# A change to a kernel

A Trainium2 kernel in raw Bass. Each change is traced through the code before it is run; then its result is given, and at the end why.

## The inputs

From the reference program:

~~~python
D_MODEL = 1024
BATCH = 1
SEQ = 512
DEPTH = 2
DEC_BATCH = 8
DEC_SEQ = 8
PAST_LEN = 512
PAGE_SIZE = 128
HEAD_DIM = 64
NSA_HEADS = D_MODEL // (2 * HEAD_DIM)
NSA_KV = 2
NSA_QPG = NSA_HEADS // NSA_KV
NSA_WIDTH = NSA_HEADS * HEAD_DIM
NSA_KV_WIDTH = NSA_KV * HEAD_DIM
CMP_LEN = 32
CMP_STRIDE = 16
CMP_HIDDEN = 2 * HEAD_DIM
SEL_LEN = 64
N_SELECT = 16
WINDOW = 512
NSA_CHUNK = 64
FORCE_SCORE = 1e9
RWKV_HEADS = D_MODEL // (2 * HEAD_DIM)
RWKV_WIDTH = RWKV_HEADS * HEAD_DIM
DECAY_LORA = 64
AAA_LORA = 64
GATE_LORA = 128
RWKV_PROJ = 3 * RWKV_WIDTH + DECAY_LORA + AAA_LORA + GATE_LORA
NSA_PROJ = NSA_WIDTH + 6 * NSA_KV_WIDTH + 3 * NSA_HEADS
EVEN_PROJ = NSA_PROJ + RWKV_PROJ
MIX_WIDTH = NSA_WIDTH + RWKV_WIDTH
CONV_WIDTH = D_MODEL
CONV_K = 3
D_FF = ((8 * D_MODEL // 3 + 255) // 256) * 256
FFN_CONV_K = 3
NUM_BUCKETS = 32
MAX_DISTANCE = 128
N_EVEN = (DEPTH + 1) // 2
N_ODD = DEPTH // 2
RMS_EPS = 1e-6
GN_EPS = 64e-5
~~~

The reference program's inputs, by name, type and shape:

~~~text
x_prompt: float32 [1, 512, 1024]
x_sample: float32 [8, 8, 1024]
cache_cmp_kv: float32 [40, 1, 128, 2, 2, 64]
cache_slc_kv: float32 [40, 1, 128, 2, 2, 64]
cache_win_kv: float32 [8, 1, 512, 2, 2, 64]
state_rwkv_wkv: float32 [8, 1, 8, 64, 64]
state_rwkv_shift: float32 [8, 1, 1792]
state_conv: float32 [8, 1, 2, 1024]
state_ffn_conv: float32 [8, 2, 2, 2816]
page_table: int32 [8, 4]
norm_mix: float32 [2, 1024]
norm_ffn: float32 [2, 1024]
rel_bias: float32 [32, 8]
w_in_even: float32 [1, 1024, 3096]
w_out_even: float32 [1, 1024, 1024]
q_norm: float32 [1, 64]
k_norm: float32 [1, 3, 64]
phi_pe: float32 [1, 2, 32, 64]
phi_w1: float32 [1, 2, 32, 64, 128]
phi_w2: float32 [1, 2, 128, 64]
rwkv_mu: float32 [1, 1792]
rwkv_w0: float32 [1, 512]
rwkv_w2: float32 [1, 64, 512]
rwkv_a0: float32 [1, 512]
rwkv_a2: float32 [1, 64, 512]
rwkv_g2: float32 [1, 128, 512]
rwkv_kk: float32 [1, 512]
rwkv_ka: float32 [1, 512]
rwkv_rk: float32 [1, 8, 64]
rwkv_ln_w: float32 [1, 512]
rwkv_ln_b: float32 [1, 512]
w_in_odd: float32 [1, 1024, 3072]
conv_w: float32 [1, 3, 1024]
w_out_odd: float32 [1, 1024, 1024]
ffn_up: float32 [2, 1024, 5632]
ffn_conv: float32 [2, 3, 2816]
ffn_down: float32 [2, 2816, 1024]
~~~

## The kernel

This version passes the check below. Parts that the changes do not touch are left out, as marked.

~~~python
import concourse.bass as bass
from concourse import mybir
import numpy as np
import math
from contextlib import ExitStack
F32 = mybir.dt.float32
F32R = mybir.dt.float32r
I32 = mybir.dt.int32
ALU = mybir.AluOpType
ACT = mybir.ActivationFunctionType
AX = mybir.AxisListType
D = 1024
KT = D // 128
TP = 512
NB, TS = 8, 8
NS = NB * TS
T = TP + NS
# ... lines 18 to 22 left out
NH = 8
W_NSA = 1304
W_RW = 1792
RT = W_RW // 128
SLAB = 2048
# ... lines 28 to 34 left out
RVL = 1168
RV0 = 638
BTW = 1040
V_MIX, V_FFN, V_CONV, V_MU, V_W0, V_A0, V_KK, V_KA, V_RK, V_LNW, V_LNB, V_ROWS = 0, 16, 32, 56, 70, 74, 78, 82, 86, 90, 94, 98
def tables():
    dist = RV0 - np.arange(RVL)
# ... lines 41 to 45 left out
    masked = np.broadcast_to(np.where(dist >= 0, 0.0, NEG).astype(np.float32)[None, :], (NH, RVL)).copy()
# ... lines 47 to 65 left out
    return dict(onehot=onehot, masked=masked, masks=masks, keep=keep, seqmask=seq, headones=head, headsum=hsum,
                headback=hback, ident2=eye[:, :64] + eye[:, 64:], center=eye - head / 64,
                ident=eye, flip=eye[::-1].copy(), wmask=wmask)
class Chain:
    def __init__(self, sem):
        self.sem, self.n, self.loop = sem, 0, None
# ... lines 72 to 87 left out
def build(nc, a, o, k):
# ... lines 89 to 91 left out
    def at(name, shape, dt, offset):
        names[0] += 1
        return nc.alloc_sbuf_tensor_at(f"{name}_{names[0]}", shape, dt, offset=offset)
# ... lines 95 to 101 left out
    def sem(name):
        if name not in sems:
            sems[name] = nc.alloc_semaphore(name)
        return sems[name]
# ... lines 106 to 111 left out
    with ctx:
# ... lines 113 to 117 left out
        ident = fixed("ident", [128, 128])
# ... lines 119 to 137 left out
        ps = ctx.enter_context(nc.psum_tensor("ps", [128, 8, 512], F32))
        rv_dram = nc.dram_tensor("rv", (NH, RVL), F32, kind="Internal").ap()
        gate_dram = nc.dram_tensor("gates", (NS, 24), F32, kind="Internal").ap()
        w_in, w_out = a["w_in_even"][0], a["w_out_even"][0]
        w_in_odd, w_out_odd = a["w_in_odd"][0], a["w_out_odd"][0]
        def cols(w, kt0, kts, c0, width):
            return w.rearrange("(t p) n -> p t n", p=128)[:, kt0:kt0 + kts, bass.ds(c0, width)]
# ... lines 145 to 221 left out
        def products(pe, st, p, q, m, bank, xs, xhi, xlo, ready=None, between=None):
# ... lines 223 to 227 left out
            for j in range(W // 128):
                if between is not None and j == 1:
                    between(pe)
                for t in range(st["kts"]):
# ... lines 232 to 234 left out
                    for n, (w, x) in enumerate(((whi, xhi), (whi, xlo), (wlo, xhi))):
# ... lines 236 to 343 left out
        def residual_out(st, hhi, hlo, first):
# ... lines 345 to 354 left out
            def sync(sp):
# ... lines 356 to 358 left out
                for lo, hi in ((0, 4), (4, 7), (7, 8)):
# ... lines 360 to 362 left out
                    sp.dma_start(ys[:, 128 * lo:128 * hi], yt[0:NS, 4, 128 * lo:128 * hi]).then_inc(y_out, 16)
# ... lines 364 to 370 left out
            def scalar(act):
                def taken(f):
                    b = pair_of(f)
                    act.wait_ge(yt_ps, f + 1)
                    for m, n in enumerate(slots(f)):
                        r = new_states[n][1]
                        act.copy(rows[n][0:r, :], ps[0:r, b + 1, 128 * m + 128:128 * m + 256])
                    act.copy(yt[0:NS, 4, 128 * f:128 * f + 128], ps[0:NS, b + 1, 0:128]).then_inc(yt_a, 1)
# ... lines 379 to 387 left out
            def tensor(pe):
                def rows_of(f):
# ... lines 390 to 394 left out
                    for m, n in enumerate(slots(f)):
                        pe.transpose(ps[0:new_states[n][1], b + 1, 128 * m + 128:128 * m + 256], new_states[n][0], ident[:, :])
                    pe.transpose(ps[0:NS, b + 1, 0:128], xT[:, f, TP:T], ident[:, :])
                    for t in range(4):
                        last = pe.transpose(ps[:, b, 128 * t:128 * t + 128], xT[:, f, 128 * t:128 * t + 128], ident[:, :])
# ... lines 400 to 681 left out
        def even_mixer():
            reg = Region(R)
            hhi, hlo = reg.take("h_hi", [128, KT, TPAD], F32R), reg.take("h_lo", [128, KT, TPAD], F32R)
            MIX = reg.at
            mixf = reg.take("mixf", [128, KT, T])
            ZQ = reg.at
            zq = reg.take("zq", [128, 5, W_NSA])
            E0 = reg.at
            def products_tok(pe, st, p, q, m, before=None):
# ... lines 691 to 696 left out
                for tok in range(5):
                    out = ps[:, 4 * (q % 2) + tok // 2, 256 * (tok % 2):256 * (tok % 2) + W]
                    if before is not None:
                        before(tok)
                    for t in range(KT):
                        if g == 0 and tok == 0 and t == 0:
                            pe.wait_ge(w0_lo, 1)
                        if g == 0 and tok == 0 and t == KT // 2:
                            pe.wait_ge(w_lo_ready, 1)
                        for n, (w, x) in enumerate(((whi, hhi), (whi, hlo), (wlo, hhi))):
                            last = pe.matmul(out, x[:, t, 128 * tok:128 * tok + 128], w[slot][:, t * W:t * W + W],
                                             start=(t == 0 and n == 0), stop=(t == KT - 1 and n == 2))
                last.then_inc(slab_done, 1)
            def take_tok(dve, st, p, q, m, c0):
                g = st["base"] + p * m + q
                W, b = min(st["width"], W_NSA - c0), 4 * (q % 2)
                dve.wait_ge(slab_done, g + 1)
                dve.tensor_copy(zq[:, 0:4, bass.ds(c0, W)].rearrange("p (b u) c -> p b u c", u=2),
                                ps[:, b:b + 2, :].rearrange("p b (u c) -> p b u c", u=2)[:, :, :, 0:W])
                dve.tensor_copy(zq[:, 4, bass.ds(c0, W)], ps[:, b + 2, 0:W]).then_inc(banks_free[q % 2], 1)
            w_slots = nc.sbuf_base + (-nc.sbuf_base) % 64
            RAW0, WHI0, WHI1, WLO0, WLO1 = (w_slots + 4 * SLAB * n for n in (0, 2, 3, 4, 5))
            assert st_rw["base"] == 6
            r = Region(E0)
            kcT = r.take("kcT", [128, 288])
            vc = r.take("vc", [128, 3, 128])
            gs = r.take("gate_s", [128, 4, 3])
            gp = r.take("gate_p", [128, 5, 24])
            gpr = r.take("gate_prompt_rev", [128, 4, 24])
            qbd = r.take("qbd", [128, NB, 64])
            kNew = [r.take("k_new", [128, NS]) for _ in range(2)]
            pt = r.take("pt", [1, 32], I32)
            EQ = r.at
# ... lines 730 to 745 stand in the diff
                    [[kw_mv[part][g][:, 32:] for g in range(2)] for part in range(2)]]
            rm = Region(MIX + 4 * 4 * T + 4 * 4 * (32 + TP))
            flip = rm.take("flip", [128, 128])
            assert rm.at <= MIX + 4 * KT * T
            rm = Region(MIX)
            hid = rm.take("hid", [128, 2, 288])
            kcn = rm.take("kcn", [128, 3, 128])
            pe_rows = rm.take("pe_rows", [16, 2, 128])
            gains = rm.take("gains", [128, 3, HD])
            w2 = rm.take("phi_w2", [128, 2, HD])
            gain_c = rm.take("gain_c", [128, HD])
            peT = rm.take("peT", [128, 2, 16])
            relb = rm.take("rel_bias", [NBK, NH])
            pe_bias = rm.take("pe_bias", [128, 2])
            kcs = rm.take("kcs", [128, 3, 2])
            assert rm.at <= MIX + 4 * 4 * T
            r = Region(TB)
            onehot, masked = r.take("onehot", [NBK, RVL]), r.take("masked", [NH, RVL])
            r = Region(TB)
            qsq = r.take("q_sq", [128, 5, 8, HD])
            rv = r.take("rv_sb", [NH, RVL])
# ... lines 767 to 772 left out
            hf = [at("hf", [128, 4, 128], F32, MIX + 4 * 4 * T + 2048 * n) for n in range(4)]
            rm = Region(MIX)
            gain_row, gain0 = rm.take("gain_row", [KT, 128]), rm.take("gain_mix", [128, KT])
            xss, xrs = rm.take("x_sum_sq", [128, 5]), rm.take("x_rstd", [128, 5])
            assert rm.at <= MIX + 2304
# ... lines 778 to 781 left out
            jobs = [(rows[0], V_ROWS, vec[:, :]), (rows[1], 66, ffnw[:, 0, :, :]), (rows[2], 66, ffnw[:, 1, :, :]),
                    (rows[3], 128, convst[:, :, :, :])]
            for l in range(2):
                for n in range(4):
                    jobs.append((rows_st[l][n], 88, ffnst[:, l, 2 * n:2 * n + 2, :, :]))
            widths = (128, 128, 128, 128, NS)
            job_place = lambda n: ps[:, (3, 7)[(n // 4) % 2], 128 * (n % 4):128 * (n % 4) + jobs[n][1]]
            x_in = [sem(f"x_in{t}") for t in range(5)]
            ident_in, gain_in, gain_ps, gain_sb, cleared = (sem(x) for x in ("ident_in", "gain_in", "gain_ps", "gain_sb", "cleared"))
            w0_hi, w0_lo, sqrt_table = sem("w0_hi"), sem("w0_lo"), sem("sqrt_table")
            HALF0 = KT // 2 * NSA_W
            xt_ps, xt_sb, ss_ready, ss_taken, std_ready, rs_ready, xs_ready = (sem(x) for x in (
                "xt_ps", "xt_sb", "x_sq_ready", "x_sq_taken", "x_std_ready", "x_rstd_ready", "x_scaled_ready"))
            hx_ps, hf_ready, h_hi_ready, h_lo_ready = sem("hx_ps"), sem("hf_ready"), sem("h_hi_ready"), sem("h_lo_ready")
# ... lines 796 to 802 stand in the diff
            n_pool = a["cache_cmp_kv"].shape[0]
            seg_a, seg_d, kc_copied = sem("seg_act"), sem("seg_dve"), sem("kc_copied")
            pt_in, cmp_ready = sem("pt_in"), sem("cmp_ready")
            kc_taken, vc_done, kc_sq, kc_ms = sem("kc_taken"), sem("vc_done"), sem("kc_sq"), sem("kc_ms")
            n_in, n_sq, n_ms, n_std, n_done, g_sig, q_t, q_ev, q_lo = (sem(x) for x in ("n_in", "n_sq", "n_ms", "n_std", "n_done", "g_sig", "q_t", "q_ev", "q_lo"))
            zq_taken, q_ev2, gpr_ps, gpr_sb = sem("zq_taken"), sem("q_ev2"), sem("gpr_ps"), sem("gpr_sb")
            gate_out, gate_in, slc_out, rel_in = sem("gate_out"), sem("gate_in"), sem("slc_out"), sem("rel_in")
            rv_ps, rv_sb, rv_out = sem("rv_ps"), sem("rv_ready"), sem("rv_out")
            raw_out = sem("raw_out")
            rows_of = (128, 128, 32)
            def load_pages(sp, st):
                for b in range(16):
                    page = sp.value_load(pt[0:1, 16 * st + b:16 * st + b + 1], min_val=0, max_val=n_pool - 1)
                    src = a["cache_cmp_kv"][bass.ds(page, 1), 0].rearrange("o (m j) k g d -> (o m) j (k g d)", j=16)
                    sp.dma_start(S[st][8 * b:8 * b + 8, :, :], src).then_inc(s_in[st], 16)
            def regroup(copy, eng, n, g, done):
                kv, st = n // 3, n % 3
                rws = rows_of[st]
                if st < 2:
                    eng.wait_ge(s_in[st], 256)
                    src = S[st][0:rws, :, 128 * kv + 64 * g:128 * kv + 64 * g + 64]
                else:
                    eng.wait_ge(s2_in[kv], 16)
                    src = S2[kv][:, :, 64 * g:64 * g + 64]
                if n >= 1:
# ... lines 828 to 834 stand in the diff
                    sp.dma_start(dst_s[b], zq[TS * b:TS * b + TS, 4, c0:c0 + 256]).then_inc(s, 16)
            def head_view(gi):
                c0, nh, s0, _ = heads[gi]
                return zq[:, :, c0:c0 + 64 * nh].rearrange("p t (h d) -> p t h d", d=HD), (qsq if gi == 0 else ksq), nh, s0
            def head_squares(act, gi):
                z, sq, nh, s0 = head_view(gi)
                act.wait_ge(zq_taken, (3, 5, 6)[gi])
                if gi == 0:
                    act.wait_ge(rv_sb, 4)
                if gi == 2:
                    act.wait_ge(n_ms, 2)
                act.activation(sq[:, :, :, :], z, ACT.Square).then_inc(n_sq, 1)
            def head_root(act, gi):
                z, sq, nh, s0 = head_view(gi)
# ... lines 849 to 855 left out
            def head_scale(dve, gi):
# ... lines 857 to 863 left out
                if gi == 0:
# ... lines 865 to 867 left out
                    last.then_inc(n_done, 1)
                else:
                    dve.tensor_tensor(z, z, gb, ALU.mult).then_inc(n_done, 1)
            with nc.Block() as block:
                @block.sync
                def _(sp):
                    sp.dma_start(ident[:, :], k["ident"]).then_inc(ident_in, 16)
                    for t in range(4):
                        sp.dma_start(xin[t][:, :], a["x_prompt"][0, 128 * t:128 * t + 128, :]).then_inc(x_in[t], 16)
                    sp.dma_start(xin[4][0:NS, :], a["x_sample"].rearrange("b t d -> (b t) d")).then_inc(x_in[4], 16)
# ... lines 878 to 910 left out
                    def bcast(dst, src, off, n):
                        sp.dma_start(dst, bass.AP(src.tensor, off, [[0, 128], [1, n]])).then_inc(n_in, 16)
# ... lines 913 to 916 left out
                    for kv in range(2):
                        sp.dma_start(w2[:, kv, :], a["phi_w2"][0, kv]).then_inc(c_in, 16)
                        sp.dma_start(pe_rows[:, kv, :], a["phi_pe"][0, kv].rearrange("(i j) d -> i (j d)", j=2)).then_inc(c_in, 16)
                    sp.dma_start(gain_c[:, :], bass.AP(a["k_norm"].tensor, a["k_norm"].offset, [[0, 128], [1, HD]])).then_inc(c_in, 16)
# ... lines 921 to 924 left out
                    sp.dma_start(rv_dram, rv[:, :]).then_inc(rv_out, 16)
# ... lines 926 to 999 left out
                def _(pe):
                    pe.wait_ge(ident_in, 16)
                    def halves_of(n, src, done):
                        t, c, w = n // 2, n % 2, widths[n // 2]
                        for q in range(4):
                            last = pe.transpose(ps[:, 4 + n % 4, 128 * q:128 * q + w], src[t][0:w, (4 * c + q) * 128:(4 * c + q + 1) * 128], ident[0:w, 0:w])
# ... lines 1006 to 1013 left out
                    pe.transpose(ps[:, 3, 0:KT], gain_row[:, :], ident[0:KT, 0:KT]).then_inc(gain_ps, 1)
# ... lines 1015 to 1024 left out
                    def token_tile(tok):
                        if tok == 0:
                            scaled_tile(0)
                        if tok < 4:
                            scaled_tile(tok + 1)
                        pe.wait_ge(h_lo_ready, 2 * tok + 2)
                    def table_rows(lo, hi):
                        pe.wait_ge(small_in, 16 * (11 + 2 + 1 + 16))
                        for n in range(lo, hi):
                            if n >= 8:
                                pe.wait_ge(small_ev, 4)
                            pe.transpose(job_place(n), jobs[n][0][:, :], ident[0:jobs[n][1], 0:jobs[n][1]]).then_inc(small_t, 1)
# ... lines 1037 to 1055 left out
                def _(dve):
# ... lines 1057 to 1105 left out
                    def taken(st, p, q, c0):
                        take_tok(dve, st, p, q, 2, c0)
# ... lines 1108 to 1126 left out
                    head_scale(dve, 1)
                    taken(st_nsa, 2, 1, 5 * NSA_W)
            with nc.Block() as block:
                @block.sync
                def _(sp):
                    sp.wait_ge(raw_out, 16 * 9)
                    for kv in range(2):
                        src = o["cmp_p"][0, 0, :, kv].rearrange("(m j) g d -> m j (g d)", j=16)
                        sp.dma_start(S2[kv][:, :, :], src).then_inc(s2_in[kv], 16)
                    sp.wait_ge(g_sig, 1)
                    sp.dma_start(gate_dram, gp[0:NS, 4, :]).then_inc(gate_out, 16)
                    sp.wait_ge(gate_out, 16)
                    for grp in range(4):
# ... lines 1140 to 1152 stand in the diff
                    for kv in range(2):
                        pe.transpose(ps[:, 7, 16 * kv:16 * kv + 16], pe_rows[:, kv, :], ident[0:16, 0:16]).then_inc(peb_ps, 1)
                    def q_of(tok, hh, rws):
                        return qsq[0:rws, tok, 2 * hh:2 * hh + 2, :].rearrange("p g d -> p (g d)")
                    for hh in range(4):
                        for tok in range(4):
                            last = pe.matmul(ps[:, hh, 128 * tok:128 * tok + 128], q_of(tok, hh, 128), flip[:, :], start=True, stop=True)
                        last.then_inc(q_t, 1)
                    for hh in range(4):
                        last = pe.transpose(ps[:, 4, 64 * hh:64 * hh + 64], q_of(4, hh, NS), ident[0:NS, 0:NS])
                    last.then_inc(q_t, 1)
                    pe.wait_ge(g_sig, 1)
                    pe.matmul(ps[:, 6, 384:480], flip[:, :], gp[:, 0:4, :].rearrange("p t n -> p (t n)"), start=True, stop=True).then_inc(gpr_ps, 1)
                    def segments(n):
                        rws = rows_of[n % 3]
                        for u in range(4):
                            e, gg, j0 = 4 * n + u, u // 2, 4 * (u % 2)
                            if gg == 0:
                                pe.wait_ge(seg_a, n + 1)
                            else:
                                pe.wait_ge(seg_d, n + 1)
                            if e < 4:
                                pe.wait_ge(q_lo, e + 1)
                            elif e % 2 == 0:
                                pe.wait_ge(ev_d, (e - 4) // 2 + 1)
                            else:
                                pe.wait_ge(ev_a, (e - 4) // 2 + 1)
                            for jj in range(4):
# ... lines 1181 to 1198 stand in the diff
                        pe.wait_ge(hid_ready, 2 * (kv + 1))
                        if kv == 0:
                            pe.wait_ge(gpr_sb, 1)
                        else:
                            pe.wait_ge(kc_taken, 1)
                        for nt in range(3):
                            for gg in range(2):
                                rws = rows_of[nt]
                                last = pe.matmul(ps[0:rws, 6, 128 * nt + 64 * gg:128 * nt + 64 * gg + 64],
                                                 hid[:, gg, 128 * nt:128 * nt + rws], w2[:, kv, :], start=True, stop=True)
                        last.then_inc(c_done, 1)
                    segments(0)
                    segments(1)
                    segments(2)
                    hidden(0)
                    segments(3)
                    outputs(0)
                    segments(4)
                    pe.wait_ge(kc_ready, 2)
                    for nt in range(3):
                        rws = rows_of[nt]
                        last = pe.transpose(ps[:, 7, 128 + 128 * nt:128 + 128 * nt + rws], kcn[0:rws, nt, :], ident[0:rws, 0:rws])
# ... lines 1221 to 1234 stand in the diff
                    act.activation(gp[:, :, :], zq[:, :, 1280:1304], ACT.Sigmoid).then_inc(g_sig, 1)
                    head_squares(act, 2)
                    act.wait_ge(peb_ps, 2)
                    act.copy(peT[:, :, :], ps[:, 7, 0:32].rearrange("p (a b) -> p a b", a=2)).then_inc(peb_ready, 1)
                    regroup(act.copy, act, 0, 0, seg_a)
                    for n in range(4):
                        act.wait_ge(q_t, n + 1)
                        for g in range(2):
                            last = act.copy(q_st[g][0:64, n, :], ps[64 * g:64 * g + 64, n, :])
                        last.then_inc(q_ev, 1)
                    head_root(act, 2)
                    def taken(n, u):
                        e, gg, j0, rws = 4 * n + u, u // 2, 4 * (u % 2), rows_of[n % 3]
                        act.wait_ge(seg_t, e + 1)
                        if n == 3:
                            act.wait_ge(hid_done, 2)
                        act.copy(KTc[:, gg, j0:j0 + 4, 128 * (n % 3):128 * (n % 3) + rws],
                                 ps[:, e % 4, :].rearrange("p (j n) -> p j n", j=4)[:, :, 0:rws]).then_inc(ev_a, 1)
                    def hidden(kv):
                        act.wait_ge(hid_done, 2 * kv + 1)
                        act.copy(pe_bias[:, kv:kv + 1], ps[:, 4, 288:289]).then_inc(act_chain.sem, 1)
                        act_chain.n += 1
                        act.wait_ge(act_chain.sem, act_chain.n)
                        for gg in range(2):
                            act.wait_ge(hid_done, 2 * kv + gg + 1)
                            if kv == 1:
                                act.wait_ge(c_done, 1)
                            act.activation(hid[:, gg, :], ps[:, 4 + gg, 0:288], ACT.Gelu_apprx_tanh, bias=pe_bias[:, kv:kv + 1]).then_inc(hid_ready, 1)
                    for n in range(6):
                        taken(n, 1)
                        if n == 2:
                            taken(n, 3)
                            regroup(act.copy, act, 3, 0, seg_a)
                            hidden(0)
                            continue
                        if n < 5:
                            regroup(act.copy, act, n + 1, 0, seg_a)
                        taken(n, 3)
                        if n == 3:
                            act.wait_ge(c_done, 1)
                            act.activation(kcn[:, 0:2, :], ps[:, 6, 0:256].rearrange("p (a b) -> p a b", a=2), ACT.Square)
                            act.activation(kcn[0:32, 2, :], ps[0:32, 6, 256:384], ACT.Square).then_inc(kc_sq, 1)
# ... lines 1277 to 1284 stand in the diff
                            for half in range(2):
                                last = act.copy(k_mv[n][0][g][64 * half:64 * half + 64, :], ps[64 * g:64 * g + 64, n, :])
                        last.then_inc(q_ev, 1)
# ... lines 1288 to 1293 stand in the diff
                @block.vector
                def _(dve):
                    def position_column(kv):
                        dve.tensor_copy(KTc[:, 0, :, 288:290], peT[:, kv, :].rearrange("p (h i) -> p i h", h=2))
                    dve.memset(qbd[:, :, :], 0.0)
                    dve.memset(KTc[:, 1, 7, 288:290], 0.0)
                    regroup(dve.tensor_copy, dve, 0, 1, seg_d)
                    head_sums(dve, 2)
                    dve.wait_ge(gpr_ps, 1)
                    dve.tensor_copy(flat(gpr[:, :, :]), ps[:, 6, 384:480]).then_inc(gpr_sb, 1)
                    for n in range(4):
                        dve.wait_ge(q_ev, n + 1)
                        for g in range(2):
                            last = dve.tensor_tensor(q_st[g][64:128, n, :], ps[64 * g:64 * g + 64, n, :], q_st[g][0:64, n, :].bitcast(F32), ALU.subtract)
                        last.then_inc(q_lo, 1)
                    dve.wait_ge(q_t, 5)
# ... lines 1310 to 1315 left out
                    dve.memset(KTc[:, 1, 0:7, 288:290], 0.0)
                    head_scale(dve, 2)
                    def taken(n, u):
                        e, gg, j0, rws = 4 * n + u, u // 2, 4 * (u % 2), rows_of[n % 3]
                        dve.wait_ge(seg_t, e + 1)
                        if n == 3:
                            dve.wait_ge(hid_done, 2)
                            if u == 0:
                                position_column(1)
                        dve.tensor_copy(KTc[:, gg, j0:j0 + 4, 128 * (n % 3):128 * (n % 3) + rws],
                                        ps[:, e % 4, :].rearrange("p (j n) -> p j n", j=4)[:, :, 0:rws]).then_inc(ev_d, 1)
                    for n in range(6):
                        taken(n, 0)
                        taken(n, 2)
                        if n < 5:
                            regroup(dve.tensor_copy, dve, n + 1, 1, seg_d)
# ... lines 1332 to 1340 left out
                            def scaled(rr, lo, hi):
                                nn = hi - lo
                                out = kcn[0:rr, lo:hi, :].rearrange("p n (g d) -> p (n g) d", g=2)
                                src = ps[0:rr, 6, 128 * lo:128 * hi].rearrange("p (n d) -> p n d", d=HD)
                                fac = kcs[0:rr, lo:hi, :].rearrange("p n (g o) -> p (n g) o", o=1).to_broadcast([rr, 2 * nn, HD])
                                dve_chain(dve, dve.tensor_tensor(out, src, fac, ALU.mult))
                                gn = gain_c[0:rr, :].rearrange("p (o d) -> p o d", o=1).to_broadcast([rr, 2 * nn, HD])
                                return dve.tensor_tensor(out, out, gn, ALU.mult)
                            scaled(128, 0, 2).then_inc(kc_ready, 1)
                            scaled(32, 2, 3).then_inc(kc_ready, 1)
                            dve.wait_ge(kc_ready, 2)
                            dve.nop().then_inc(kc_taken, 1)
                        if n == 4:
# ... lines 1354 to 1360 stand in the diff
                        dve_chain(dve, dve.tensor_copy(kc_mv[0][g][64:128, :], src))
                        for half in range(2):
                            dve.tensor_tensor(kc_mv[1][g][64 * half:64 * half + 64, :], src, kc_mv[0][g][64 * g:64 * g + 64, :].bitcast(F32), ALU.subtract)
                    for n in range(2):
                        dve.wait_ge(q_ev, 5 + n)
                        for g in range(2):
                            for half in range(2):
                                rows = slice(64 * half, 64 * half + 64)
                                last = dve.tensor_tensor(k_mv[n][1][g][rows, :], ps[64 * g:64 * g + 64, n, :], k_mv[n][0][g][rows, :].bitcast(F32), ALU.subtract)
            r = Region(E2)
            onat = r.take("onat", [128, 4, 512])
            assert r.at == E2 + 8192
            r.at += 2 * 4 * BTW
# ... lines 1374 to 1383 left out
            KV_early = [[[at("kv_rows", [128, 4, 256], F32, place + 4096 * n) for n in range(2)] for place in (WHI0 + 4 * SLAB * g, WLO0 + 4 * SLAB * g)]
# ... lines 1385 to 1387 left out
            def load_group(sp, grp, K):
                for s2 in range(2):
                    b = 2 * grp + s2
                    for pg in range(4):
                        page = sp.value_load(pt[0:1, 4 * b + pg:4 * b + pg + 1], min_val=0, max_val=n_pool - 1)
                        src = a["cache_slc_kv"][bass.ds(page, 1), 0].rearrange("o t k g d -> (o t) (k g d)")
                        sp.dma_start(K[0][s2][:, pg, :], src).then_inc(kvp_in[grp][s2], 16)
                    sp.dma_start(K[1][s2][:, :, :], a["cache_win_kv"][b, 0].rearrange("(t p) k g d -> p t (k g d)", p=128)).then_inc(kvw_in[grp][s2], 16)
            on_t, on_ev, ptc_act, pts_ready, ps_ready = sem("on_t"), sem("on_ev"), sem("ptc_act"), sem("pts_ready"), sem("ps_ready")
            U = 4 * NH
            SBs = r.take("bias_past", [128, TP])
            SBn = r.take("bias_new", [128, 4, NS])
            SBc = r.take("bias_cmp", [128, 2, 128])
            wm = r.take("wmask", [128, TS])
            SB0 = r.at - 2048 - 1024 - 1024 - 32
            tab_zero, tab_in = sem("tab_zero"), sem("tab_in")
            with nc.Block() as block:
                @block.sync
                def _(sp):
                    for h in range(NH):
# ... lines 1408 to 1414 stand in the diff
                                sp.dma_start(SBs[64 * s2:64 * s2 + 64, :],
                                             bass.AP(rv_dram.tensor, RV0 - TP, [[RVL, NH], [-1, TS], [1, TP]])).then_inc(tab_in, 16)
                            sp.wait_ge(tab_zero, 1)
                            for s2 in range(2):
                                for grp in range(4):
                                    c0 = TS * (2 * grp + s2)
                                    sp.dma_start(SBn[64 * s2:64 * s2 + 64, grp, c0:c0 + TS],
                                                 bass.AP(rv_dram.tensor, RV0, [[RVL, NH], [-1, TS], [1, TS]])).then_inc(tab_in, 16)
                        if h == 3:
                            load_group(sp, 0, KV_early[0])
                        if h == 1:
                            kv_out(sp, 768, o["slc_p"][0, 0], o["slc_s"][:, 0].rearrange("b t k g d -> b t (k g d)"), slc_out)
                            kv_out(sp, 1024, o["win_p"][0, 0], o["win_s"][:, 0, 504:512].rearrange("b t k g d -> b t (k g d)"), slc_out)
# ... lines 1428 to 1432 left out
                def _(pe):
                    def scores(u, branches):
# ... lines 1435 to 1446 left out
                        for n, (out, keys) in enumerate(jobs):
# ... lines 1448 to 1453 left out
                            pe.matmul(out, q, keys[0], start=True, stop=False)
                            last = pe.matmul(out, q, keys[1], start=False, stop=True)
# ... lines 1456 to 1460 left out
                    for u in range(U):
# ... lines 1462 to 1466 left out
                        for kt in range(qt + 1):
                            last = pe.transpose(ps[:, 5, 128 * kt:128 * kt + 128], sS[s][:, 128 * kt:128 * kt + 128], ident[:, :])
# ... lines 1469 to 1474 left out
                        for kt in range(qt + 1):
                            pe.transpose(ps[:, 6, 128 * kt:128 * kt + 128], sW[s][:, 128 * kt:128 * kt + 128], ident[:, :])
# ... lines 1477 to 1480 left out
                        pe.transpose(ps[0:32, 4, 256:384], sC[s][:, :], ident[:, :]).then_inc(pt_ready, 1)
# ... lines 1482 to 1487 left out
                        for n, (PT, c0) in enumerate(((PTs, 896), (PTw, 1152))):
                            if n == 1:
                                pe.wait_ge(pt_dve, u + 1)
                            for kt in range(qt + 1):
                                pe.matmul(O[:, 64 * (n + 1):64 * (n + 2)], PT[:, kt, :], zq[:, kt, c0 + 64 * g:c0 + 64 * g + 64],
                                                 start=(kt == 0), stop=(kt == qt))
                        pe.wait_ge(ptc_act, u + 1)
                        pe.matmul(O[:, 0:64], PTc[:, :], vc[0:32, 2, 64 * g:64 * g + 64], start=True, stop=True).then_inc(o_ready, 1)
                    for qt in range(4):
                        pe.wait_ge(o_taken, U)
                        for c in range(4):
                            last = pe.matmul(ps[:, qt, 128 * c:128 * c + 128], onat[:, qt, 128 * c:128 * c + 128], flip[:, :], start=True, stop=True)
                        last.then_inc(on_t, 1)
                @block.vector
                def _(dve):
                    def masked_max(u):
# ... lines 1504 to 1510 stand in the diff
                        B = BT[h % 2]
                        s_cmp, s_win = (ps[:, 2 + s, 0:32], ps[:, 2 + s, 32:32 + nk]) if qt < 3 else (ps[:, 4, 0:32], ps[:, 2 + s, 0:nk])
                        dve.tensor_tensor_reduce(sC[s][:, :], s_cmp, B[:, y0 + 31:y0 + 31 + 16 * 31 + 1:16], 1.0, FLOOR,
                                                 ALU.add, ALU.max, mx[:, s, 0:1])
                        dve.tensor_tensor_reduce(sS[s][:, 0:nk], ps[:, s, 0:nk], B[:, y0:y0 + nk], 1.0, FLOOR, ALU.add, ALU.max, mx[:, s, 1:2])
                        dve.tensor_tensor_reduce(sW[s][:, 0:nk], s_win, B[:, y0:y0 + nk], 1.0, FLOOR, ALU.add, ALU.max,
                                                 mx[:, s, 2:3]).then_inc(s_taken, 1)
                        dve.wait_ge(s_taken, u + 1)
                        dve.tensor_scalar(mx[:, s, :], mx[:, s, :], -1.0, None, ALU.mult).then_inc(m_ready, 1)
                    masked_max(0)
                    masked_max(1)
                    dve.memset(SBn[:, :, :], NEG)
                    dve.memset(SBc[:, :, :], NEG).then_inc(tab_zero, 1)
# ... lines 1524 to 1566 left out
            KV = KV_early + [[[r.take("kv_rows", [128, 4, 256]) for _ in range(2)] for _ in range(2)],
                             [[at("kv_rows", [128, 4, 256], F32, place + 4096 * n) for n in range(2)] for place in (MIX + 4 * 4 * T, RAW0 + 4 * SLAB)]]
            SBw = r.take("bias_win", [128, TP])
            S2 = [r.take("s_past", [128, TP + NS]) for _ in range(2)]
# ... lines 1571 to 1588 left out
            with nc.Block() as block:
# ... lines 1590 to 1597 left out
                def _(pe):
                    def keys(n):
                        grp, s2, br = n // 4, (n // 2) % 2, n % 2
                        if br == 0:
                            pe.wait_ge(kvp_in[grp][s2], 64)
                            pe.wait_ge(kvw_in[grp][s2], 16)
                        if n >= 2:
                            pe.wait_ge(kT_sb, n - 1)
                        for pg in range(4):
                            last = pe.transpose(ps[:, br, 128 * pg:128 * pg + 128], KV[grp][br][s2][:, pg, 0:128], ident[:, :])
                        last.then_inc(kT_ps, 1)
# ... lines 1609 to 1621 left out
                    def group_scores(grp):
                        keys(4 * grp)
                        for n in range(4 * grp, 4 * grp + 4):
                            if n % 4 < 3:
                                keys(n + 1)
                            scores(n)
                    def outputs_back(grp):
# ... lines 1629 to 1631 left out
                        pe.transpose(ps[0:64, 4, 384:512], acc[:, :], ident[:, :]).then_inc(so_t, 1)
                    group_scores(0)
                    for grp in range(4):
                        pe.wait_ge(sp_ready, grp + 1)
                        for br in range(2):
                            for kt in range(4):
                                last = pe.transpose(ps[:, 5 + br, 128 * kt:128 * kt + 128], S2[br][:, 128 * kt:128 * kt + 128], ident[:, :])
# ... lines 1639 to 1641 left out
                        for br in range(2):
                            pe.transpose(ps[0:64, 7, 128 * br:128 * br + 128], S2[br][:, TP:TP + NS], ident[:, :])
                        pe.transpose(ps[:, 7, 256:384], Sc[:, :], ident[:, :]).then_inc(spt_ready, 1)
# ... lines 1645 to 1649 left out
                        for s2 in range(2):
                            rows = slice(64 * s2, 64 * s2 + 64)
                            b = 2 * grp + s2
                            for br, c0 in ((0, 896), (1, 1152)):
# ... lines 1654 to 1656 left out
                                pe.matmul(out, PTn[:, br, rows], zq[0:64, 4, c0:c0 + 128], start=False, stop=True)
# ... lines 1658 to 1661 left out
                def _(act):
                    def keys(grp):
                        for n in range(4 * grp, 4 * grp + 4):
                            act.wait_ge(kT_ps, n + 1)
                            if n >= 2:
                                act.wait_ge(kS_done, n - 1)
                            act.copy(kT[n % 2][:, :], ps[:, n % 2, :]).then_inc(kT_sb, 1)
# ... lines 1669 to 1676 left out
                    keys(0)
                    for grp in range(4):
# ... lines 1679 to 1686 left out
                        if grp < 3:
                            keys(grp + 1)
# ... lines 1689 to 1696 left out
                def _(dve):
# ... lines 1698 to 1706 left out
                    for par in range(2):
                        for s2 in range(2):
                            c0 = 64 * par + 32 * s2
                            dve.tensor_copy(SBc[64 * s2:64 * s2 + 64, par, c0:c0 + 31], SBs[64 * s2:64 * s2 + 64, 31:31 + 16 * 30 + 1:16])
                    dve.tensor_copy(SBw[:, TS:TP], SBs[:, TS:TP])
                    dve_chain(dve, dve.tensor_tensor(SBw[:, 0:TS], SBs[:, 0:TS], wm[:, :], ALU.add))
                    def take_scores(grp):
# ... lines 1714 to 1716 left out
                        for br in range(2):
                            dve.tensor_tensor_reduce(S2[br][:, 0:TP], ps[:, 2 + br, :], (SBs, SBw)[br][:, :], 1.0, FLOOR, ALU.add, ALU.max, mx2[:, br:br + 1])
                            dve.tensor_tensor_reduce(S2[br][:, TP:TP + NS], ps[:, 4, 64 * br:64 * br + 64], SBn[:, grp, :], 1.0, FLOOR, ALU.add, ALU.max,
# ... lines 1720 to 1745 left out
            RZ = MIX + 4 * KT * T
# ... lines 1747 to 1771 left out
            WHI0, WLO0 = slots_at + 2 * 4 * SLAB, slots_at + 4 * 4 * SLAB
# ... lines 1773 to 1782 left out
            with nc.Block() as block:
# ... lines 1784 to 1857 left out
                def _(pe):
                    def tile(i):
# ... lines 1860 to 1865 left out
                        for t in range(KT):
                            c = 256 * t + 128 * j
                            for m, (w, x) in enumerate(((whi, hhi), (whi, hlo), (wlo, hhi))):
# ... lines 1869 to 1886 left out
                    for i in range(14):
                        tile(i)
                        if i == 0:
                            pe.wait_ge(sh_in, 16)
                            pe.transpose(ps[:, 6, 0:NB * RT], sh_rows[:, :], ident[0:NB * RT, 0:NB * RT]).then_inc(sh_t, 1)
# ... lines 1892 to 1939 left out
            assert r.at <= MIX
            BO = [at("bonus_in", [128, T], F32, WHI0), at("bonus_in", [128, T], F32, WLO0)]
# ... lines 1942 to 1945 left out
            r = Region(WHI0 + 4096)
            masks, cmat = r.take("masks", [128, 8, CH]), r.take("center", [128, 128])
            assert r.at <= WHI0 + 4 * SLAB
# ... lines 1949 to 2060 left out
            assert r.at <= MIX, r.at - MIX
# ... lines 2062 to 2066 left out
            assert r.at <= MIX
            pdiag = at("p_diag", [128, NB, CH], F32, R + 20480)
            r = Region(WHI0)
            Vt = [r.take("v_token", [128, 8, CH]) for _ in range(2)]
            assert r.at <= WHI0 + 4096
# ... lines 2072 to 2080 left out
            assert r.at <= WHI0
# ... lines 2082 to 2126 left out
            def main_tensor(pe):
# ... lines 2128 to 2212 left out
                def products_in(u):
# ... lines 2214 to 2223 left out
                    tok = lambda g: token_cols(n0 + g // 4)
                    for g in G8:
                        last = pair(pe, wide8(B, g), zz[:, ROW_B + g % 4, tok(g)], zz[:, g % 4:ROW_A + g % 4 + 1:ROW_A, tok(g)])
                    last.then_inc(g1_ps, 1)
                    for g in G8:
                        last = pair(pe, wide8(B + 2, g), zz[:, ROW_K + g % 4, tok(g)], zz[:, g % 4:ROW_A + g % 4 + 1:ROW_A, tok(g)])
                    last.then_inc(g2_ps, 1)
                    pe.wait_ge(lr_sb, u + 1)
                    for g in G8:
                        last = pair(pe, cols8(B, g), zz[:, ROW_A + g % 4, tok(g)], zz[:, ROW_B + g % 4, tok(g)])
                    last.then_inc(g3_ps, 1)
                    for g in G8:
                        last = pair(pe, cols8(B + 1, g), zz[:, ROW_A + g % 4, tok(g)], id2)
                    last.then_inc(at_ps, 1)
                    pe.wait_ge(kk_sb, u + 1)
                    for g in G8:
                        last = pair(pe, cols8(B + 2, g), zz[:, ROW_V + g % 4, tok(g)], id2)
# ... lines 2241 to 2641 left out
_INS = ["x_prompt", "x_sample", "cache_cmp_kv", "cache_slc_kv", "cache_win_kv", "state_rwkv_wkv",
        "state_rwkv_shift", "state_conv", "state_ffn_conv", "page_table", "norm_mix", "norm_ffn",
        "rel_bias", "w_in_even", "w_out_even", "q_norm", "k_norm", "phi_pe", "phi_w1", "phi_w2",
# ... lines 2645 to 2671 left out
~~~

## The check

Each version is built for the chip and then run in the instruction-level simulator with its race detector on. The run must end, and the outputs must be finite and agree with the reference within bounds. A version can fail by a data race, a semaphore race, a deadlock, NaN or inf, wrong values, a read of memory that it has not written, or a refusal by the build. The simulator fills memory that was never written with NaN and refuses most reads of bytes that still belong to an earlier tile. The race detector takes semaphore waits and drains, with what follows from them, as order. Queue order serves between TensorE's matmuls and transposes, except in the row-tile case below; on another engine it does not order a compute instruction's write after an earlier compute instruction's read, whatever the distance. It also counts as data races, when nothing orders them, two engines on one PSUM bank and 32-partition quadrant, reads included; two matmuls from different row tiles of one tiling mode into one bank and quadrant; and two Pool instructions in which different Q7 cores both read or both write the same 16 partitions, the cores being counted from each operand's start partition. A wait on an engine's compute instruction covers its earlier compute instructions. Most reads of SBUF or PSUM bytes last written under another tensor's name are refused, padding included.

## Change 1, to the kernel above

~~~diff
--- before.py
+++ after.py
@@ -730,16 +730,16 @@
             q_st = [r.take("q_st", [128, 4, TP], F32R), at("q_st", [128, 4, TP], F32R, WHI1)]
             E2 = r.at
             def load_bias(sp, h):
-                sp.dma_start(BT[h % 2][:, :], bass.AP(rv_dram.tensor, h * RVL, [[1, 128], [1, BTW]])).then_inc(bt_in, 16)
+                sp.dma_start(BT[h % 2][:, :], bass.AP(rv_dram.tensor, h * RVL, [[1, 128], [1, BTW]])).then_inc(bt_in[h % 2], 16)
             BT = [at("BT", [128, BTW], F32, E2 + 8192 + 4 * BTW * n) for n in range(2)]
-            bt_in = sem("bt_in")
+            bt_in = [sem("bt_even_in"), sem("bt_odd_in")]
             rs = r.take("rs", [128, 5, 12])
             TB = r.at
             KTc = r.take("segT", [128, 2, 8, 290])
             S = [r.take("seg", [128, 16, 256]), at("seg", [128, 16, 256], F32, RAW0)]
             S2 = [at("seg_prompt", [32, 16, 128], F32, place) for place in (WHI0, WLO1)]
             segr = at("seg_by_group", [128, 2, 16, HD], F32, WLO0)
-            w1 = at("phi_w1", [128, 16, 128], F32, MIX + 4 * 4 * T)
+            w1 = [at("phi_w1", [128, 16, 128], F32, place) for place in (MIX + 4 * 4 * T, WHI0)]
             kw_mv = [[at("kw_mv", [128, 32 + TP], F32R, MIX + 4 * 4 * T + 4 * (32 + TP) * (2 * part + g)) for g in range(2)] for part in range(2)]
             kc_mv = [[kw_mv[part][g][:, 0:32] for g in range(2)] for part in range(2)]
             k_mv = [[[at("k_mv", [128, TP], F32R, WLO1 + 4 * TP * (2 * part + g)) for g in range(2)] for part in range(2)],
@@ -796,7 +796,7 @@
             small_in, small_t, small_ev = sem("small_in"), sem("small_t"), sem("small_ev")
             RC = RVL // 4
             heads = ((0, 8, 0, 0), (768, 2, 8, 1), (1024, 2, 10, 2))
-            c_in, s_in, s2_in, seg_t, w1_in = sem("c_in"), [sem("seg_in0"), sem("seg_in1")], [sem("seg_prompt0"), sem("seg_prompt1")], sem("seg_t"), sem("w1_in")
+            c_in, s_in, s2_in, seg_t, w1_in = sem("c_in"), [sem("seg_in0"), sem("seg_in1")], [sem("seg_prompt0"), sem("seg_prompt1")], sem("seg_t"), [sem("w1_key_in"), sem("w1_value_in")]
             ev_d, ev_a = sem("segT_dve"), sem("segT_act")
             hid_done, hid_ready, c_done, peb_ps, peb_ready, kc_ready, kc_t = (sem(x) for x in (
                 "hid_done", "hid_ready", "c_done", "peb_ps", "peb_ready", "kc_ready", "kc_t"))
@@ -828,7 +828,7 @@
                     eng.wait_ge(seg_t, 4 * n - 2 + 2 * g)
                 copy(segr[0:rws, g, :, :], src).then_inc(done, 1)
             def load_w1(sp, kv):
-                sp.dma_start(w1[:, :, :], a["phi_w1"][0, kv].rearrange("(i j) d e -> (j d) i e", j=2)).then_inc(w1_in, 16)
+                sp.dma_start(w1[kv][:, :, :], a["phi_w1"][0, kv].rearrange("(i j) d e -> (j d) i e", j=2)).then_inc(w1_in[kv], 16)
             def kv_out(sp, c0, dst_p, dst_s, s):
                 sp.dma_start(dst_p.rearrange("(t p) k g d -> p t (k g d)", p=128), zq[:, 0:4, c0:c0 + 256]).then_inc(s, 16)
                 for b in range(NB):
@@ -1140,13 +1140,13 @@
                         for s2 in range(2):
                             src = bass.AP(gate_dram.tensor, (2 * grp + s2) * TS * 24, [[3, NH], [24, TS], [1, 3]])
                             sp.dma_start(gs[64 * s2:64 * s2 + 64, grp, :], src).then_inc(gate_in, 16)
-                    sp.wait_ge(hid_done, 2)
+                    sp.wait_ge(seg_a, 3)
+                    sp.wait_ge(seg_d, 3)
                     load_w1(sp, 1)
                     sp.wait_ge(gate_in, 128)
                     sp.wait_ge(hid_done, 4)
                     load_bias(sp, 0)
                     load_bias(sp, 1)
-                    sp.wait_ge(bt_in, 32)
                 @block.tensor
                 def _(pe):
                     pe.wait_ge(c_in, 80)
@@ -1181,18 +1181,28 @@
                                 src = segr[0:rws, gg, 2 * (j0 + jj):2 * (j0 + jj) + 2, :].rearrange("p j d -> p (j d)")
                                 last = pe.transpose(ps[:, e % 4, 128 * jj:128 * jj + rws], src, ident[0:rws, 0:rws])
                             last.then_inc(seg_t, 1)
+                    def keys():
+                        pe.wait_ge(n_done, 3)
+                        for n, c0 in enumerate((768, 1024)):
+                            for tok in range(4):
+                                last = pe.transpose(ps[:, n, 128 * tok:128 * tok + 128], zq[:, tok, c0:c0 + 128], ident[:, :])
+                            last.then_inc(q_t, 1)
+                        for n, c0 in enumerate((768, 1024)):
+                            last = pe.transpose(ps[:, 2, 64 * n:64 * n + 64], zq[0:NS, 4, c0:c0 + 128], ident[0:NS, 0:NS])
+                        last.then_inc(q_t, 1)
                     def hidden(kv):
                         pe.wait_ge(ev_d, 6 * (kv + 1))
                         pe.wait_ge(ev_a, 6 * (kv + 1))
                         if kv == 0:
                             pe.wait_ge(q_lo, 5)
                         else:
+                            keys()
                             pe.wait_ge(hid_ready, 2)
-                        pe.wait_ge(w1_in, 16 * (kv + 1))
+                        pe.wait_ge(w1_in[kv], 16)
                         for gg in range(2):
                             n = 289 - gg
                             for i in range(16):
-                                last = pe.matmul(ps[:, 4 + gg, 0:n], w1[:, i, :], KTc[:, gg, i % 8, i // 8:i // 8 + n],
+                                last = pe.matmul(ps[:, 4 + gg, 0:n], w1[kv][:, i, :], KTc[:, gg, i % 8, i // 8:i // 8 + n],
                                                  start=(i == 0), stop=(i == 15))
                             last.then_inc(hid_done, 1)
                     def outputs(kv):
@@ -1221,14 +1231,6 @@
                     last.then_inc(kc_t, 1)
                     segments(5)
                     hidden(1)
-                    pe.wait_ge(n_done, 3)
-                    for n, c0 in enumerate((768, 1024)):
-                        for tok in range(4):
-                            last = pe.transpose(ps[:, n, 128 * tok:128 * tok + 128], zq[:, tok, c0:c0 + 128], ident[:, :])
-                        last.then_inc(q_t, 1)
-                    for n, c0 in enumerate((768, 1024)):
-                        last = pe.transpose(ps[:, 2, 64 * n:64 * n + 64], zq[0:NS, 4, c0:c0 + 128], ident[0:NS, 0:NS])
-                    last.then_inc(q_t, 1)
                     outputs(1)
                 @block.scalar
                 def _(act):
@@ -1277,8 +1279,8 @@
                             act.wait_ge(kc_ms, 1)
                             act.activation(kcs[:, 0:2, :], kcs[:, 0:2, :], ACT.Sqrt)
                             act.activation(kcs[0:32, 2, :], kcs[0:32, 2, :], ACT.Sqrt).then_inc(kc_sq, 1)
-                    hidden(1)
                     act.wait_ge(seg_d, 6)
+                    act.wait_ge(hid_done, 2)
                     for n in range(2):
                         act.wait_ge(q_t, 6 + n)
                         for g in range(2):
@@ -1288,6 +1290,7 @@
                     act.wait_ge(q_t, 8)
                     for n in range(2):
                         last = act.copy(kNew[n][:, :], ps[:, 2, 64 * n:64 * n + 64])
+                    hidden(1)
                     act.wait_ge(c_done, 2)
                     act.copy(vc[:, 0:2, :], ps[:, 6, 0:256].rearrange("p (a b) -> p a b", a=2))
                     act.copy(vc[0:32, 2, :], ps[0:32, 6, 256:384]).then_inc(vc_done, 1)
@@ -1354,7 +1357,8 @@
                             dve.wait_ge(kc_t, 1)
                             dve.tensor_copy(kcT[:, :], ps[:, 7, 128:128 + 288]).then_inc(kc_copied, 1)
                             dve.wait_ge(kc_copied, 1)
-                    dve.wait_ge(hid_done, 4)
+                    dve.wait_ge(hid_done, 2)
+                    dve.wait_ge(seg_a, 6)
                     for g in range(2):
                         src = kcT[64 * g:64 * g + 64, 256:288]
                         dve.tensor_copy(kc_mv[0][g][0:64, :], src)
@@ -1408,7 +1412,7 @@
                         if h >= 2:
                             sp.wait_ge(s_taken, 4 * (h - 1))
                             load_bias(sp, h)
-                            sp.wait_ge(bt_in, 16 * (h + 1))
+                            sp.wait_ge(bt_in[h % 2], 16 * (h // 2 + 1))
                         if h == 2:
                             sp.dma_start(wm[:, :], k["wmask"]).then_inc(tab_in, 16)
                             for s2 in range(2):
@@ -1504,7 +1508,7 @@
                         h, qt, s = u // 4, u % 4, u % 2
                         nk = 128 * (qt + 1)
                         dve.wait_ge(s_ready, u + 1)
-                        dve.wait_ge(bt_in, 16 * (h + 1))
+                        dve.wait_ge(bt_in[h % 2], 16 * (h // 2 + 1))
                         if u >= 2:
                             dve.wait_ge(pt_ready, u - 1)
                         y0 = 511 - 128 * qt
~~~

### Trace

1. Hunks in order.
   - `bt_in` becomes a list of two semaphores by head parity.
   - `w1` becomes two buffers: `MIX + 4*4*T` as before, and `WHI0`.
   - `w1_in` becomes a list of two.
   - `load_w1` indexes both by `kv`.
   - On the sync queue, the second weight load waits `seg_a` 3 and `seg_d` 3 instead of `hid_done` 2, and the closing `bt_in` 32 wait goes.
   - On PE, the key transposes (banks 0, 1, 2, `q_t` 6 to 8) move into `keys()`, called in `hidden(1)` before its matmuls.
   - On ACT, `hidden(1)` moves after the `k_mv` and `kNew` copies, and a `hid_done` 2 wait is added.
   - On DVE, `hid_done` 4 becomes 2, plus `seg_a` 6.
   - In the next block, the sync and DVE waits on `bt_in` are rewritten by parity.

2. Space and overlap of `w1[1]`. It holds 16*128*4 = 8192 bytes per partition, and a slot is 4*SLAB = 8192, so it fills slot 2 exactly. `S[1]` at `RAW0` takes 16*256*4 = 16384 bytes, slots 0 and 1, and stops at `WHI0`. `q_st[1]` begins at `WHI1`, slot 3. Up to the next block the sharers are therefore `S2[0]`, the old slab weights and, in that block, `KV_early[0]`.

3. Can the DMA into `w1[1]` overtake readers of `S2[0]`? `S2[0]` is read by `regroup` with n = 2 (kv 0, st 2), ACT for g 0 and DVE for g 1. Each copy does `then_inc(done, 1)`. ACT's sequence is regroup 0, then 1, 2, 3, 4, 5 in trips 0 to 4, so `seg_a` 3 is exactly the completion of n = 2; DVE likewise gives `seg_d` 3. Both waits precede `load_w1(sp, 1)`, and the read of n = 2 itself waited `s2_in[0]` 16. Partitions 32 to 127 are not covered by `S2[0]`; there the earlier accesses are slab matmul reads, and before them ACT's write in `split_hi` and Pool's read in `split_lo`, which those matmuls had waited for through `w_lo_ready`. `regroup` n = 2 waited `seg_t` 6 or more, an increment of a PE instruction after those matmuls, and MATMULs complete in program order by the Trainium skill's TensorE page. That side is ordered.

4. Are the weights read under the right name and after landing? PE does `pe.wait_ge(w1_in[kv], 16)` and reads `w1[kv]`. Each semaphore has one DMA, so 16 means the data has all landed, as the Trainium skill's DMA page states. `KV_early[0]` is written at h = 3 of the next block, while sync already waited `hid_done` 4 in this block. Closed.

5. Does the sync wait create a cycle? `seg_a` 3 needs ACT trip 1, hence `seg_t` 6, hence PE segments 0 and 1, which need page loads, `q_lo` and ev counts. None needs `w1[1]`. The gate transfers before it need only `g_sig`. No cycle.

6. PSUM for `keys()`. Before it PE waits `ev_d` 12 and `ev_a` 12. DVE takes u = 0 and 2 in six trips, 12 increments; ACT takes u = 1 and 3, also 12. All reads of banks 0 to 3 are finished. `n_done` 3 comes from `head_scale(dve, 2)`, issued before the DVE loop. Earlier `q_t` is 4 + 1 = 5, so the three groups give 6, 7, 8, matching `6 + n` and 8. Sample transposes in bank 2 both start at row 0, so no second row tile appears. The following matmuls write banks 4 and 5 while ACT reads 0, 1, 2: disjoint.

7. Is bank 4 or 5 still being read when `hidden(1)` starts? `hid_ready` 2 is waited after `keys()`. It comes from ACT's second gelu of `hidden(0)`, after the `pe_bias` copy, and a wait covers earlier ACT instructions.

8. ACT order after its loop. It waits `seg_d` 6, `hid_done` 2, then `q_t` 6. Writing `k_mv[0]` at `WLO1` follows reads of `S2[1]` in `regroup` n = 5. DVE's read is covered by `seg_d` 6. ACT's own earlier read is not ordered by its queue; `q_t` 6 was signalled after PE passed `segments(5)`, which waited `seg_a` 6. That chain closes it. `k_mv[1]` lies over `w1[0]`, whose final reader is now `hidden(0)`, completed at `hid_done` 2. PE does not need ACT's `hidden(1)` until `outputs(1)`, so the swapped order has no loop: `q_t` 8 precedes `hid_done` 3 on PE.

9. DVE tail. `kc_mv` occupies the first 32 columns of `kw_mv`, 4*544*4 = 8704 bytes over `w1[0]`'s 8192; `flip` starts beyond. `hid_done` 2 frees `w1[0]`. The source `kcT` was waited through `kc_copied`. The copies and subtracts on `k_mv` wait `q_ev` 5 and 6, still increments of the ACT copies in the same count: four, one earlier from the sample step, or as the passing numbering has it; `q_ev` numbering is not moved because the same copies stand in the same order. DVE reading bank 0 while ACT reads bank 1 is on separate banks, and `q_ev` separates the same bank.

10. Correcting step 9's count: the printed ACT loop gives `q_ev` 1 to 4, then the k copies give 5 and 6. No fifth increment is needed, so `5 + n` pairs with copy n.

11. ACT `hidden(1)` itself. It waits `hid_done` 3 and 4 and `c_done` 1 before overwriting `hid`; `outputs(1)` then waits `hid_ready` 4. `vc` follows `c_done` 2 as printed. `act_chain.n` counts in ACT issue order, and the moved call keeps that order.

12. Bias tables. BT spans E2 + 8192 to E2 + 16512, inside `KTc` (18560 bytes from TB). `hid_done` 4 precedes both loads, and PE's matmuls had waited all `KTc` writers. With the closing wait gone, the loads may be in flight into the next block. DVE h = 0 waits `bt_in[0]` 16, h = 1 `bt_in[1]` 16, h = 2 `bt_in[0]` 32, h = 7 `bt_in[1]` 64; the loads per parity number 1, 1, 2, 4. `load_bias(sp, 2)` follows `s_taken` 4, which DVE reached only after `bt_in[0]` 16, so no two increments on one semaphore overlap. In that block `onat` ends at E2 + 8192 and `r.at += 2 * 4 * BTW` skips BT. Lines 1374 to 1383 are not printed.

13. The riskiest new access is the load of `w1[1]` over `S2[0]`; `sp.wait_ge(seg_a, 3)` with `sp.wait_ge(seg_d, 3)` closes it. The early `kw_mv` writes rest on `hid_done` 2, and BT in flight on the parity waits. No fault was found, so the forecast is a pass.

Verdict before the run: it passes the check (chance of passing: 88 in 100).

### Result

The version passed the check.

## Why change 1 passed

A near version failed with a semaphore race:

~~~text
SemaphoreRace: DVE (I-3563) waits for semaphore $127 bt_in >= 16, which can be met by SP (I-1903) (incremented it to 16) and also by SP (I-1904) (incremented it to 32): on hardware the wait may pass after either.
~~~

From that version to this one:

~~~diff
--- before.py
+++ after.py
@@ -731,7 +731,7 @@
             E2 = r.at
             def load_bias(sp, h):
-                sp.dma_start(BT[h % 2][:, :], bass.AP(rv_dram.tensor, h * RVL, [[1, 128], [1, BTW]])).then_inc(bt_in, 16)
+                sp.dma_start(BT[h % 2][:, :], bass.AP(rv_dram.tensor, h * RVL, [[1, 128], [1, BTW]])).then_inc(bt_in[h % 2], 16)
             BT = [at("BT", [128, BTW], F32, E2 + 8192 + 4 * BTW * n) for n in range(2)]
-            bt_in = sem("bt_in")
+            bt_in = [sem("bt_even_in"), sem("bt_odd_in")]
             rs = r.take("rs", [128, 5, 12])
             TB = r.at
@@ -1413,5 +1413,5 @@
                             sp.wait_ge(s_taken, 4 * (h - 1))
                             load_bias(sp, h)
-                            sp.wait_ge(bt_in, 16 * (h + 1))
+                            sp.wait_ge(bt_in[h % 2], 16 * (h // 2 + 1))
                         if h == 2:
                             sp.dma_start(wm[:, :], k["wmask"]).then_inc(tab_in, 16)
@@ -1509,5 +1509,5 @@
                         nk = 128 * (qt + 1)
                         dve.wait_ge(s_ready, u + 1)
-                        dve.wait_ge(bt_in, 16 * (h + 1))
+                        dve.wait_ge(bt_in[h % 2], 16 * (h // 2 + 1))
                         if u >= 2:
                             dve.wait_ge(pt_ready, u - 1)
~~~

The weak place is the dropped `sp.wait_ge(bt_in, 32)`. Without it both bias loads, issued back to back after `hid_done` 4, can still be in flight when the next block's DVE waits for head 0.

On one shared `bt_in`, DVE's wait for 16 could be met by either load. That is the near version's message: the wait "can be met by SP (I-1903)" and "also by SP (I-1904)", likely the loads of heads 0 and 1. The Trainium skill's DMA page gives the chip's side: two DMAs in flight on one semaphore can fill each other's count, so a wait may pass before the first has landed.

Here `bt_in[h % 2]` gives each BT buffer its own semaphore. Head 0 waits for 16 on the even one and head 1 for 16 on the odd one. A parity's next load waits `s_taken` at `4 * (h - 1)`, which is 4 for head 2. DVE signals that only after its head-0 wait passed, so each threshold has one possible increment.

The original kernel kept one semaphore safe with the closing wait for 32: both loads had landed before sync left the block.

The weight load into `WHI0` is held by `seg_a` 3 and `seg_d` 3.

The trace in hindsight. The forecast was right. Step 12 decided it: it saw that the loads may be in flight across the block and counted the parity semaphores, 16, 16, 32 and 64 for heads 0, 1, 2 and 7, which recount correctly.

Step 9 is false at "four, one earlier from the sample step": the printed ACT loop gives `q_ev` 1 to 4 and the key copies 5 and 6, as step 10 corrects. Its "copies and subtracts on `k_mv` wait `q_ev` 5 and 6" is also inexact: on `k_mv` DVE only subtracts, and the copies are ACT's, which raise `q_ev`.

Step 3's account of partitions 32 to 127, "the earlier accesses are slab matmul reads", rests on left-out lines, and step 12 notes others. The pass settles both for the simulator only. Step 13 ranked the `WHI0` load as riskiest, while the near run failed at the bias loads, which it mentions last.

To carry over. When a change removes a wait that let two DMAs on one semaphore both land, check whether a later wait for the first count can now be met by either DMA. One semaphore per buffer, with each reload issued only after the consumer's earlier wait has passed, keeps each count unambiguous.
